# A change to a kernel

A Trainium2 kernel in raw Bass. Each change is traced through the code before it is run; then its result is given, and at the end why.

## The inputs

From the reference program:

~~~python
D_MODEL = 2048
BATCH = 1
SEQ = 256
DEPTH = 1
HEAD_DIM = 64
N_MIX_HEADS = D_MODEL // HEAD_DIM
A_HEADS = 3 * N_MIX_HEADS // 8
B_GROUPS = N_MIX_HEADS // 4
C_HEADS = N_MIX_HEADS - A_HEADS - B_GROUPS
A_WIDTH = A_HEADS * HEAD_DIM
B_WIDTH = B_GROUPS * HEAD_DIM
C_WIDTH = C_HEADS * HEAD_DIM
D_MIX = A_WIDTH + B_WIDTH + C_WIDTH
DILATED_PATTERNS = ((128, 1), (512, 4), (2048, 16))
BLOCK = 128
REL_BUCKETS = 32
REL_MAX_DISTANCE = 2048
CHUNK = 128
W_LORA = 64
A_LORA = 64
G_LORA = 256
C_LORA = W_LORA + A_LORA + G_LORA
C_IN_COLS = 3 * C_WIDTH + C_LORA
RWKV_GN_EPS = 64e-5
MEM_TOKENS = 256
MEM_HEADS = 4
MEM_HEAD_DIM = 128
MEM_INNER = MEM_HEADS * MEM_HEAD_DIM
D_FF = 5632
CONV_WIDTH = 3
IN_COLS = 3 * A_WIDTH + 2 * B_WIDTH + C_IN_COLS
NORM_EPS = 1e-6
NEG_INF = -1e30
DEPTH_2 = 2
HEAD_DIM_2 = 128
WINDOW = 128
RMS_EPS = 1e-6
NEG_INF_2 = -1e30
SWA_HEADS = 8
SWA_KV_HEADS = 2
SWA_WIDTH = SWA_HEADS * HEAD_DIM_2
SWA_KV_WIDTH = SWA_KV_HEADS * HEAD_DIM_2
def setup_inputs(seed=0):
    out = dict(first_inputs(seed))
    for name, value in second_inputs(seed + 1).items():
        if name != "x":
            out[name + "_2"] = value
    return out
def setup_inputs(seed=0):
    import zlib
    import numpy as np
    out = dict(_drawn_inputs(seed))
    spreads = {}
    factors = {'rwkv_a0': 3.366,
     'rwkv_k_k': 8.0,
     'rwkv_ln_bias': 8.0,
     'ffn_conv_b': 7.701,
     'norm_g_2': 8.0,
     'swa_sink_2': 8.0,
     'mla_q_norm_2': 8.0,
     'mla_w_uq_2': 3.237,
     'mla_kv_norm_2': 8.0,
     'diff_lambda_2': 2.766,
     'diff_subln_2': 8.0,
     'final_norm_2': 2.865}
    for name, (base, spread) in spreads.items():
        noise = np.random.default_rng([zlib.crc32(name.encode()), seed]).standard_normal(out[name].shape)
        drawn = base * np.exp(spread * noise) if base else spread * noise
        out[name] = jnp.asarray(drawn.astype(out[name].dtype))
    for name, factor in factors.items():
        out[name] = (out[name] * factor).astype(out[name].dtype)
    return out
~~~

## The kernel

This version passes the check below. Parts that the changes do not touch are left out, as marked.

~~~python
from contextlib import ExitStack
import math
import numpy as np
import concourse.bass as bass
from concourse import mybir
F32 = mybir.dt.float32
F32R = mybir.dt.float32r
I32 = mybir.dt.int32
ALU = mybir.AluOpType
ACT = mybir.ActivationFunctionType
AX = mybir.AxisListType
P = 128
S = 256
TB = S // P
D = 2048
KB = D // P
HD = 64
A_H, B_G, C_H = 12, 8, 12
A_W, B_W, C_W = A_H * HD, B_G * HD, C_H * HD
# ... lines 20 to 28 left out
LAYERS = 2
# ... lines 30 to 53 left out
        self.pe1, self.act1, self.dve1, self.pool1 = chain.n
    def __getitem__(self, name):
        return self.value[name]
class Stage:
# ... lines 58 to 60 left out
        self.n_cols, self.units, self.kb, self.n = n_cols, units, kb, kb * n_cols
# ... lines 62 to 68 left out
    def unit(self, g):
        return self.U + self.units * g
    def parity(self, g):
# ... lines 72 to 88 left out
def lanes_of(n_lanes, lengths):
    left, jobs, nxt = [0] * n_lanes, [[] for _ in range(n_lanes)], 0
# ... lines 91 to 99 left out
def hybrid_two_blocks(nc, I, out):
    with ExitStack() as ctx:
# ... lines 102 to 107 left out
        h_hi, h_lo = h_both[:, 0], h_both[:, 1]
# ... lines 109 to 111 left out
        w_hi = sb("w_hi", [P, 2, 2048], F32R)
        w_lo = sb("w_lo", [P, 2, 2048], F32R)
# ... lines 114 to 116 left out
        arena = sb("arena", [P, ARENA])
# ... lines 118 to 125 left out
        PS = ctx.enter_context(nc.psum_tensor("PS", [P, 8, 512], F32))
# ... lines 127 to 134 left out
        def sp_(at, *dims):
            return view(spare, at, dims)
        def rw(at, *dims):
            return view(raw_flat, at, dims)
        def ar(at, *dims):
            return view(arena, at, dims)
        def sd(at, *dims):
            return view(side, at, dims)
# ... lines 143 to 153 left out
        CAT = 12032
# ... lines 155 to 179 left out
        hi_made, lo_made, unit_used, act_evac, dve_evac, squared, gained = (
# ... lines 181 to 214 left out
        ST2 = []
        for layer in range(LAYERS):
# ... lines 217 to 225 left out
        class Group:
            def __init__(self, st, c, i=None):
                self.st, self.c, self.i = st, c, i
                self.parity = st.parity(c)
                if st.wide is not None:
                    self.bank = st.wide_bank(c)
                self.first = st.unit(c)
                self.g = self.plus(2, c)
            def plus(self, by, k):
                return k if self.i is None else self.i * by + k
            def unit(self, k):
                return self.plus(2 * self.st.units, self.first + k)
            def slot_filled(self, j):
                return self.plus(8 * self.st.units, 16 * ((self.first + j) // 4 + 1))
            def number(self, k):
                return self.plus(2, self.st.G + self.c + k)
        def end_of(st):
            return Group(st, st.groups - 1)
        def load_units(sp, q, first=0, end=None):
            st = q.st
            for j in range(first, end or st.units):
                slot = (q.first + j) % 4
# ... lines 248 to 254 left out
                sp.dma_start(dst, src).then_inc(landed[slot], 16)
# ... lines 256 to 258 left out
        def split_hi(act, q, j):
            st, slot = q.st, (q.first + j) % 4
            if st is ST_UP:
                act.wait_ge(right_landed[slot], q.plus(32, 16 * (q.c + 1)))
            act.wait_ge(landed[slot], q.slot_filled(j))
            if q.first + j >= 2:
                act.wait_ge(unit_used, q.unit(j - 1))
            act.activation(w_hi[:, slot % 2, :st.n], raw[:, slot, :st.n], ACT.Copy).then_inc(hi_made, 1)
        def split_lo(dve, q, j):
            st, slot = q.st, (q.first + j) % 4
            dve.wait_ge(hi_made, q.unit(j + 1))
            dve.tensor_tensor(w_lo[:, slot % 2, :st.n], raw[:, slot, :st.n], w_hi[:, slot % 2, :st.n].bitcast(F32),
                              ALU.subtract).then_inc(lo_made, 1)
        def evac_scalar(act, q):
            act.wait_ge(unit_used, q.unit(q.st.units))
            q.st.scalar_evac(act, q)
        def evac_vector(dve, q):
            dve.wait_ge(unit_used, q.unit(q.st.units))
            q.st.vector_evac(dve, q)
        def group_scalar(act, q, before=None, made=0):
# ... lines 279 to 289 left out
        def group_vector(dve, q, before=None, made=0, between=iter(())):
# ... lines 291 to 321 left out
        def products_scalar(act, st, before=None, made=0, more=False, opening=None, ahead=None, ends=True):
# ... lines 323 to 329 left out
        def products_vector(dve, st, before=None, made=0, more=False, opening=None, ahead=None, scale=iter(())):
# ... lines 331 to 341 left out
        def three_pass(pe, ps, l_hi, l_lo, r_hi, r_lo, start, stop, skip=False):
            pe.matmul(ps, l_hi, r_hi, start=start, stop=False, skip_group_check=skip)
            pe.matmul(ps, l_hi, r_lo, start=False, stop=False, skip_group_check=skip)
            return pe.matmul(ps, l_lo, r_hi, start=False, stop=stop, skip_group_check=skip)
        def multiply(pe, q, j, row=None, ready=None):
            st, bank, slot = q.st, (2 * q.parity, 2 * q.parity + 1), (q.first + j) % 2
            if j == 0 and st.G + q.c >= 2:
                late = 0 if st.wide == 0 and q.c == 0 and q.i is None else -1
                pe.wait_ge(act_evac, q.number(late))
                pe.wait_ge(dve_evac, q.number(late))
            pe.wait_ge(lo_made, q.unit(j + 1))
            if ready:
                ready()
            wh = w_hi[:, slot, :st.n].rearrange("p (k n) -> p k n", k=st.kb)
            wl = w_lo[:, slot, :st.n].rearrange("p (k n) -> p k n", k=st.kb)
            end = st.units * st.kb - 1
            last = None
            if st.tok:
                c0, n = st.tok
                at_once = bool(st.ch)
                for t in range(TB):
                    for k in range(st.kb):
                        kk = j * st.kb + k
                        o = PS[:, bank[1], t * n:(t + 1) * n] if at_once else PS[:, bank[t], :n]
                        hi, lo = st.left(kk) if st.left else (h_hi[:, kk, :], h_lo[:, kk, :])
# ... lines 367 to 371 left out
            if st.wide is not None:
                c0, n = st.ch
                for c in range(n // P):
# ... lines 375 to 380 left out
                    for k in range(st.kb):
                        kk = j * st.kb + k
                        pe.matmul(sums, wh[:, k, cs], h_both[:, :, kk, :], start=kk == 0, stop=False, skip_group_check=True)
                    for k in range(st.kb):
                        kk = j * st.kb + k
                        last = pe.matmul(sums[:, 0, :], wl[:, k, cs], h_hi[:, kk, :], start=False, stop=kk == end,
                                         skip_group_check=True)
            elif st.ch:
                c0, n = st.ch
                for c in range(n // P):
                    for k in range(st.kb):
                        kk = j * st.kb + k
                        o = PS[:, bank[c // 2], (c % 2) * S:(c % 2 + 1) * S]
                        cs = slice(c0 + c * P, c0 + (c + 1) * P)
# ... lines 395 to 400 stand in the diff
            for g in range(1 if opening else 0, st.groups):
                for j in range(st.units):
                    multiply(pe, Group(st, g), j, row if g == 1 and j == 0 else None)
                    yield
        def size(ap):
            return int(np.prod(ap.shape[1:]))
        def plain_evac(st, dst_a, dst_b):
            def scalar(act, q):
                d = dst_a(q.g)
                act.activation(d, PS[:, 2 * q.parity, :size(d)], ACT.Copy).then_inc(act_evac, 1)
            def vector(dve, q):
                d = dst_b(q.g)
                dve.tensor_copy(d, PS[:, 2 * q.parity + 1, :size(d)]).then_inc(dve_evac, 1)
            st.scalar_evac, st.vector_evac = scalar, vector
        def scaled_evac(st, dst_a, dst_b, scale):
            def scalar(act, q):
                d = dst_a(q.g)
                act.wait_ge(scale.pool, scale["rstd"])
                act.activation(d, PS[:, 2 * q.parity, :size(d)], ACT.Copy, scale=scale.rstd[:, 0:1]).then_inc(act_evac, 1)
            def vector(dve, q):
                d = dst_b(q.g)
                dve.wait_ge(scale.pool, scale["rstd"])
                dve.tensor_scalar(d, PS[:, 2 * q.parity + 1, :size(d)], scale.rstd[:, 1:2], None, ALU.mult)\
                   .then_inc(dve_evac, 1)
            st.scalar_evac, st.vector_evac = scalar, vector
        def scaled_to_channels(st, at, blk0, scale):
            def half(g, b):
                return blocks_in(arena[:, bass.ds(g * 1024 + (at + blk0 * S + 512 * b), 512)], 2)
            def scalar(act, q):
                act.activation(half(q.g, 0), blocks_in(PS[:, 2 * q.parity, :], 2), ACT.Copy).then_inc(act_evac, 1)
            def vector(dve, q):
# ... lines 432 to 434 left out
                dve.wait_ge(act_evac, q.number(1))
                dve.tensor_tensor(half(q.g, 0), half(q.g, 0), row, ALU.mult).then_inc(dve_evac, 1)
# ... lines 437 to 447 left out
        def scaled_wide_evac(st, dst, scale):
# ... lines 449 to 451 left out
            def scalar(act, q):
                act.activation(blocks_in(dst(q.g), n), wide_sums(q, 0, 0, n), ACT.Copy).then_inc(act_evac, 1)
            def vector(dve, q):
                d = blocks_in(dst(q.g), n)
                dve.wait_ge(act_evac, q.number(1))
# ... lines 457 to 459 left out
                dve.tensor_tensor(d, d, scale.row.unsqueeze(1).to_broadcast([P, n, S]), ALU.mult).then_inc(dve_evac, 1)
            st.scalar_evac, st.vector_evac = scalar, vector
        def wide_evac(st, dst):
            n = st.ch[1] // P
            def scalar(act, q):
                act.activation(blocks_in(dst(q.g), n), wide_sums(q, 0, 0, n), ACT.Copy).then_inc(act_evac, 1)
            def vector(dve, q):
                d = blocks_in(dst(q.g), n)
                dve.wait_ge(act_evac, q.number(1))
                dve.tensor_tensor(d, d, wide_sums(q, 1, 0, n), ALU.add).then_inc(dve_evac, 1)
# ... lines 470 to 476 left out
        def bc_scalar(act, q):
            act.activation(ar(Z_C, 512), PS[:, 2 * q.parity, :], ACT.Copy).then_inc(act_evac, 1)
        def bc_vector(dve, q):
            dve.tensor_copy(z_b[:, :, 768:1024], PS[:, 2 * q.parity + 1, :].rearrange("p (t n) -> p t n", t=TB))\
               .then_inc(dve_evac, 1)
# ... lines 482 to 484 left out
        def vb_scalar(act, q):
            bank = PS[:, 2 * q.parity, :]
            act.activation(z_v[:, 0, 512:768], bank[:, 0:256], ACT.Copy)
            act.activation(z_b[:, 0, 0:256], bank[:, 256:512], ACT.Copy).then_inc(act_evac, 1)
        def vb_vector(dve, q):
            bank = PS[:, 2 * q.parity + 1, :]
            dve.tensor_copy(z_v[:, 1, 512:768], bank[:, 0:256])
            dve.tensor_copy(z_b[:, 1, 0:256], bank[:, 256:512]).then_inc(dve_evac, 1)
# ... lines 493 to 497 left out
        def sandwich(st, ssq4, sums0):
# ... lines 499 to 502 left out
            def scalar(act, q):
                bank = PS[:, 2 * q.parity, :]
                act.activation(chunk(squares, 0, q.g), bank, ACT.Square, accum_out=ssq4[:, 0, bass.ds(q.g, 1)])
                act.activation(chunk(cat, 0, q.g), bank, ACT.Copy).then_inc(act_evac, 1)
            def vector(dve, q):
                bank = PS[:, 2 * q.parity + 1, :]
                dve.tensor_tensor(chunk(y, 1, q.g), bank, ga(q.g), ALU.mult)
                dve.tensor_copy(chunk(cat, 1, q.g), bank).then_inc(dve_evac, 1)
            def scalar_end(act, q):
                act.wait_ge(dve_evac, q.number(1))
                act.activation(chunk(squares, 1, q.g), chunk(cat, 1, q.g), ACT.Square,
                               accum_out=ssq4[:, 1, bass.ds(q.g, 1)]).then_inc(squared, 1)
            def vector_end(dve, q):
                dve.wait_ge(act_evac, q.number(1))
                dve.tensor_tensor(chunk(y, 0, q.g), chunk(cat, 0, q.g), ga(q.g), ALU.mult).then_inc(gained, 1)
            def scalar_last(act, q):
                act.wait_ge(first_rows, st.early)
                scalar(act, q)
                act.wait_ge(unit_used, q.unit(q.st.units))
# ... lines 522 to 525 left out
            def vector_rest(dve):
                q = end_of(st)
                dve.tensor_tensor(chunk(y, 1, q.g), PS[:, 2 * q.parity + 1, :], ga(q.g), ALU.mult).then_inc(dve_evac, 1)
                dve.wait_ge(dve_evac, q.number(1))
            st.scalar_evac, st.vector_evac, st.scalar_end, st.vector_end = scalar, vector, scalar_end, vector_end
            st.scalar_last, st.vector_last, st.vector_rest = scalar_last, vector_last, vector_rest
        def sandwich_in_place(st, ssq4, sums0):
# ... lines 533 to 536 left out
            def scalar(act, q):
                bank = PS[:, 2 * q.parity, :]
                act.activation(chunk(0, q.g), bank, ACT.Copy)
                act.activation(ar(FF_JUNK, 512), bank, ACT.Square, accum_out=ssq4[:, 0, bass.ds(q.g, 1)])\
                   .then_inc(act_evac, 1)
# ... lines 542 to 638 left out
        def quarters_ready(add):
            def ready(pe, k):
                if k % 4 == 0:
                    pe.wait_ge(add.dve, add[f"x{k // 4}"])
# ... lines 643 to 717 left out
        def turn_pair_tensor(pe, j, n, block, ready=None):
# ... lines 719 to 723 left out
            for k in (2 * n, 2 * n + 1):
                for t in range(TB):
                    at = ((k % 2) * 2 + t) * P
# ... lines 727 to 749 left out
        def opening_tensor(pe, st, j, block, ready=None):
# ... lines 751 to 759 left out
        def opening_scalar(act, st, j, gain=None, rows=iter(()), made=1):
# ... lines 761 to 772 left out
        def opening_vector(dve, st, j, gain=None, rows=iter(()), made=1):
# ... lines 774 to 785 left out
        def unscaled_opening_scalar(act, st, j, gain, squares=iter(()), made=1):
# ... lines 787 to 803 left out
        def unscaled_opening_vector(dve, st, j, gain, quarters=iter(()), made=1):
# ... lines 805 to 819 left out
        def rows_ready(nj):
            def ready(pe, k):
                if k in (0, 4, 8):
                    pe.wait_ge(nj.act, nj[f"a{k // 4}"])
                    pe.wait_ge(nj.dve, nj[f"b{k // 4}"])
# ... lines 825 to 829 left out
        def add_vector(dve, j, ssq, y=y):
# ... lines 831 to 844 left out
        def prepare_tensor(pe):
# ... lines 846 to 849 left out
            for n in range(CB // 2):
# ... lines 851 to 854 left out
                for k in range(2):
                    for t_ in range(TB):
                        at = (t_ * 2 + k) * P
# ... lines 858 to 875 left out
        def prepare_vector(dve):
            for n, k0 in enumerate(SHIFTS):
                diff, z = ar(CAT + (A_W + B_W) * (n % 2), 3, S), zc[:, k0:k0 + 3, :]
# ... lines 879 to 1037 left out
        def lane_of(name, banks, mem, mats, rr, sa, s1, solve, le):
            at_, first = mem
            return dict(name=name, chain=Chain(new, name), banks=banks, mats=mats, kk=at_(first, S), a=at_(first + S, S),
                        bt=at_(first + 2 * S, S), R=rr[0](rr[1], 2, P), SA=sa[0](sa[1], 2, P), S1=s1[0](s1[1], P),
                        X=solve[0](solve[1], 4, P), XT=solve[0](solve[1] + 512, 4, P),
                        U=solve[0](solve[1] + 1024, 4, P), L=le[0](le[1], S), E=le[0](le[1] + S, S),
# ... lines 1044 to 1072 left out
        def own(bank, c=0):
# ... lines 1074 to 1076 left out
        def block_views(j):
            lane, b = j.lane, j.b
            U = lane["U"]
            return (lane, *lane["banks"], zc[:, b, :], zc[:, CB + b, :], U[:, 0:2, :].rearrange("p i t -> p (i t)"),
                    U[:, 2:4, :].rearrange("p i t -> p (i t)"), slice(b * P, (b + 1) * P))
        def recur_tensor(pe, j):
            lane, A, B, r, k, u0, u1, bs = block_views(j)
            mats, X, XT, U, a, kk, bt = (lane[n] for n in ("mats", "X", "XT", "U", "a", "kk", "bt"))
# ... lines 1085 to 1189 left out
        def recur_scalar(act, j):
            lane, A, B, r, k, u0, u1, bs = block_views(j)
            XT, a, kk, bt, L, E = (lane[n] for n in ("XT", "a", "kk", "bt", "L", "E"))
# ... lines 1193 to 1248 left out
        def recur_vector(dve, j):
            lane, A, B, r, k, u0, u1, bs = block_views(j)
            mats, X, XT, U, a, kk, L, E = (lane[n] for n in ("mats", "X", "XT", "U", "a", "kk", "L", "E"))
# ... lines 1252 to 1351 left out
        def finish_tensor(pe, j, made, bank, at=0):
# ... lines 1353 to 1374 left out
        def finish_vector(dve, j, made, bank, mean, var, sq, vb_, at0=0, gates_made=None):
# ... lines 1376 to 1440 left out
        a_norm.kind, a_norm.lane, a_norm.ssq, a_norm.rstd = "norm", head_lanes[1], col(2), col(2)
# ... lines 1442 to 1519 left out
        def put_aside(dve, j):
# ... lines 1521 to 1524 left out
            for t_ in range(TB):
                at = t_ * P + (h % 2) * HD
# ... lines 1527 to 1532 left out
        def attention_norm_scalar(act, j):
# ... lines 1534 to 1536 left out
            act.activation(attention_junk(0), cat[:, 0, 0:A_W], ACT.Square, accum_out=j.ssq[:, 0:1]).then_inc(j.act, 1)
# ... lines 1538 to 1572 left out
        def rounds(n):
            for _ in range(n):
                yield
# ... lines 1576 to 1591 left out
                yield from finish_tensor(pe, j, j.made, j.lane["bank"])
# ... lines 1593 to 1621 left out
        ZT, ZTOK = 0, 4608
# ... lines 1623 to 1625 left out
        W_UQ, W_UKV, DIST, DISTM = 16128, 18432, 20480, 20992
        SINK, LAM, SUBLN, TRIG, INV, POS = 21504, 21512, 21768, 21896, 22024, 22056
        AV, AG, CQ, CKV, KR, BG, CV, CG = 0, 256, 1280, 1664, 1920, 1984, 2496, 3008
        def heads(lanes, n, name, pairs, scale, v, put, put_steps, bias=None, sink=None, put_act=""):
            jobs = []
# ... lines 1631 to 1639 left out
        LANE_BANKS = (2, 3, 0, 1, 4, 5, 6, 7)
        lanes = [dict(chain=Chain(new, f"lane{n}", ("pe", "act", "dve")), bank=LANE_BANKS[n], s=sp_(1024 * n, 512), p=sp_(1024 * n + 512, 512), nm=col(2),
# ... lines 1642 to 1645 left out
        local_lanes = [dict(chain=Chain(new, f"local{n}", ("pe", "act", "dve")), bank=4 + n, s=local_room(n)[0], p=local_room(n)[1], nm=col(2),
                            den=col(2), ex=col(2)) for n in range(4)]
        def on_lanes(jobs, picks, waits, lanes=lanes):
            per_lane = []
            for lane, picked in zip(lanes, picks):
                made = []
                for n, i in enumerate(picked):
                    job = jobs[i]
                    j = Steps(lane["chain"], pe=job["pe"], act=job["act"], dve=job["dve"])
                    j.job, j.lane, j.starts = job, lane, waits if n == 0 else None
                    job["steps"] = j
                    made.append(j)
                per_lane.append(made)
            return per_lane
        def head_tensor(pe, j):
            job, bank, s_, p_ = j.job, j.lane["bank"], j.lane["s"], j.lane["p"]
            if j.starts:
                j.starts(pe)
            else:
# ... lines 1665 to 1672 stand in the diff
                                     stop=m == len(job["pairs"]) - 1)
            last.then_inc(j.pe, 1)
            yield
            yield
            pe.wait_ge(j.act, j["exp1"])
            for kb in range(TB):
                for t_ in range(TB):
                    last = pe.transpose(PS[:, bank, (kb * TB + t_) * P:(kb * TB + t_ + 1) * P],
                                        p_[:, t_ * S + kb * P:t_ * S + (kb + 1) * P], ident[:, :])
# ... lines 1682 to 1685 left out
            for t_ in range(TB):
                for kb in range(TB):
                    last = pe.matmul(PS[:, bank, t_ * P:(t_ + 1) * P], s_[:, (kb * TB + t_) * P:(kb * TB + t_ + 1) * P],
                                     job["v"][:, kb, :], start=kb == 0, stop=kb == TB - 1)
# ... lines 1690 to 1842 left out
        def mem_starts(pe):
            pe.wait_ge(act_evac, ST_MEM_Q.G1)
            pe.wait_ge(dve_evac, ST_MEM_Q.G1)
# ... lines 1846 to 1853 left out
        def up_scalar(act, q):
            if q.c >= 2:
                act.wait_ge(gated_made, q.plus(2, q.c - 1))
            act.activation(rows_up[:, q.parity, :, :], wide_sums(q, 0), ACT.Copy).then_inc(act_evac, 1)
        up_scale = []
        def up_vector(dve, q):
            scale, = up_scale
            dve.wait_ge(act_evac, q.number(1))
# ... lines 1862 to 1865 left out
            dve.tensor_tensor(up, up, scale.row.unsqueeze(1).to_broadcast([P, 4, S]), ALU.mult).then_inc(dve_evac, 1)
        def conv_scalar(act, q):
            act.wait_ge(dve_evac, q.number(1))
# ... lines 1869 to 1885 left out
        def gate_scalar(act, q):
            act.wait_ge(taps, q.plus(4, 2 * q.c + 2))
            act.activation(conv[:, q.parity, 0:2, :], conv[:, q.parity, 0:2, :], ACT.Gelu_apprx_tanh).then_inc(gelu_made, 1)
        def gate_vector(dve, q):
            dve.wait_ge(gelu_made, q.plus(2, q.c + 1))
            dve.tensor_tensor(act_ff[:, bass.ds(q.g * (2 * S), 2 * S)],
                              conv[:, q.parity, 0:2, :].rearrange("p c n -> p (c n)"),
                              conv[:, q.parity, 2:4, :].rearrange("p c n -> p (c n)"), ALU.mult).then_inc(gated_made, 1)
# ... lines 1894 to 1945 left out
        def down_first_scalar(act):
            before = end_of(ST_UP)
            for j in range(ST_DOWN.units):
                act.wait_ge(gated_made, 2 * j + 2)
                if j == FF_EARLY // 4:
                    act.wait_ge(unit_used, ST_UP.U1)
                act.activation(down_hi(j), gated_blocks(j), ACT.Copy).then_inc(ff_hi, 1)
                split_hi(act, Group(ST_DOWN, 0), j)
# ... lines 1954 to 1960 left out
        def down_first_vector(dve):
            before = end_of(ST_UP)
            for j in range(ST_DOWN.units):
# ... lines 1964 to 1966 left out
                split_lo(dve, Group(ST_DOWN, 0), j)
                if j == 1:
                    evac_vector(dve, before)
                elif j == 2:
                    conv_vector(dve, before)
                elif j == 3:
                    gate_vector(dve, before)
                yield
        w_uq, w_ukv = ar(W_UQ, 3, 768), ar(W_UKV, 2, 1024)
# ... lines 1976 to 1984 stand in the diff
        places = Steps(Chain(new, "places"), pool="d0 d1", act="abs sin",
                       dve="dist far dist_far pos a0 a1 cos k0 k1 k2 r0 r1 over add0 under add1 clip")
        pos_f = col(TB)
        d_i = arena[:, DISTM:DISTM + TB * S].bitcast(I32)
        k_i = arena[:, POS:POS + 128].bitcast(I32)
        k_f = arena[:, POS + 128:POS + 256]
        turns = ar(TRIG, 128)
        def places_vector(dve):
# ... lines 1993 to 2011 left out
            dve.tensor_scalar(k_f, turns, 1 / (2 * math.pi), None, ALU.mult).then_inc(places.dve, 1)
# ... lines 2013 to 2025 left out
            dve.tensor_scalar(k_f, turns, math.pi, -2 * math.pi, ALU.is_gt, ALU.mult).then_inc(places.dve, 1)
            dve.wait_ge(places.dve, places["over"])
            dve.tensor_tensor(turns, turns, k_f, ALU.add).then_inc(places.dve, 1)
            dve.wait_ge(places.dve, places["add0"])
            dve.tensor_scalar(k_f, turns, -math.pi, 2 * math.pi, ALU.is_lt, ALU.mult).then_inc(places.dve, 1)
            dve.wait_ge(places.dve, places["under"])
            dve.tensor_tensor(turns, turns, k_f, ALU.add).then_inc(places.dve, 1)
            dve.wait_ge(places.dve, places["add1"])
            dve.tensor_scalar(turns, turns, 3.1415925, -3.1415925, ALU.min, ALU.max).then_inc(places.dve, 1)
            yield
            yield
        def places_scalar(act):
# ... lines 2038 to 2046 left out
            act.activation(turns, turns, ACT.Sin).then_inc(places.act, 1)
# ... lines 2048 to 2053 left out
        def kv_evac(st, scale):
            def scalar(act, q):
# ... lines 2056 to 2059 left out
                last.then_inc(act_evac, 1)
            def vector(dve, q):
                dve.wait_ge(scale.dve, scale["row"])
                dve.tensor_tensor(ar(ZT + 8 * S, 2, S), blocks_in(PS[:, 2 * q.parity, :], 2),
                                  scale.row.unsqueeze(1).to_broadcast([P, 2, S]), ALU.mult).then_inc(dve_evac, 1)
            st.scalar_evac, st.vector_evac = scalar, vector
        def out2_scalar(act, q):
            act.activation(y2[:, bass.ds(q.g * 512, 512)], PS[:, 2 * q.parity, :], ACT.Copy).then_inc(act_evac, 1)
        def out2_vector(dve, q):
            xs = x[:, 1, bass.ds(q.g * 512, 512)]
            dve.tensor_tensor(xs, xs, PS[:, 2 * q.parity + 1, :], ALU.add).then_inc(dve_evac, 1)
        def out2_vector_end(dve, q):
            dve.wait_ge(act_evac, q.number(1))
# ... lines 2073 to 2077 left out
        def out2_vector_last(dve, q):
            out2_vector_end(dve, q)
            dve.wait_ge(unit_used, q.unit(q.st.units))
# ... lines 2081 to 2084 left out
        def squares_of(layer):
            def scalar_end(act, q):
# ... lines 2087 to 2089 left out
                for t in (0, 1) if q.c == q.st.groups - 1 else (1, 0):
                    if t:
                        act.wait_ge(dve_evac, q.number(1))
# ... lines 2093 to 2099 left out
        for layer, st in enumerate(ST2):
# ... lines 2101 to 2117 left out
        L2 = []
        for layer in range(LAYERS):
            L2.append(dict(
# ... lines 2121 to 2125 left out
                diff=Steps(diff_chain, act="silu", pool="cg0 cg1 rstd", dve="mean n00 n01 n10 n11"),
# ... lines 2127 to 2204 left out
        def ranks_scalar(act, layer):
# ... lines 2206 to 2208 left out
            for (c0, nb, gname, dst), n in zip(RANKS, "qk"):
                wd = nb * P
                if n == "q":
                    act.wait_ge(act_evac, ST2[layer]["tok_end"].G1)
                    act.wait_ge(places.act, places["sin"])
                    for js in L2[layer]["local"][2:]:
                        act.wait_ge(js[-1].pe, js[-1]["mixed"])
                act.activation(ar(QR, wd), ztok[:, 0, c0:c0 + wd], ACT.Square,
                               accum_out=L2[layer][n + "ss"][:, 0:1]).then_inc(r.act, 1)
# ... lines 2218 to 2230 left out
            for blk in range(3):
# ... lines 2232 to 2234 left out
                act.activation(ar(QRT + blk * S, S), PS[:, turn_bank(b), 0:S], ACT.Copy).then_inc(r.act, 1)
        def ranks_vector(dve, layer):
            r = L2[layer]["ranks"]
            yield
            for (c0, nb, gname, dst), n in zip(RANKS, "qk"):
                wd, ss, rs = nb * P, L2[layer][n + "ss"], L2[layer][n + "rs"]
                if n == "q":
                    dve.wait_ge(dve_evac, ST2[layer]["tok_end"].G1)
                    dve.wait_ge(act_evac, ST2[layer]["tok_end"].G1)
                square_vector(dve, ztok[:, 1, c0:c0 + wd], ar(QR + 512, wd), ss).then_inc(r.dve, 1)
# ... lines 2245 to 2276 left out
        def ranks_gpsimd(pool, layer):
            r = L2[layer]["ranks"]
            for n in "qk":
                pool.wait_ge(r.dve, r[n + "mean"])
                power_minus_half(pool, L2[layer][n + "rs"], 2).then_inc(r.pool, 1)
# ... lines 2282 to 2285 left out
        def put_gated(g0):
            def put(dve, j, t_, ps, rden):
                h = j.job["h"]
                if j.job["name"] == "swa" and t_ == 0:
                    g = L2[j.job["layer"]]["gates"]
# ... lines 2291 to 2294 left out
        def put_diff(dve, j, t_, ps, rden):
            h, second = j.job["h"] // 2, j.job["h"] % 2
            d = diff_out[:, t_, h * P:(h + 1) * P]
# ... lines 2298 to 2301 left out
            first = j.job["mate"]["steps"]
            dve.tensor_tensor(rden, rden, L2[layer]["neg_lam"], ALU.mult).then_inc(j.dve, 1)
            dve.wait_ge(j.dve, j[f"lam{t_}"])
            dve.wait_ge(first.dve, first[f"put{t_}"])
            dve.scalar_tensor_tensor(out=d, in0=ps, scalar=rden, in1=d, op0=ALU.mult, op1=ALU.add).then_inc(j.dve, 1)
        def put_diff_scalar(act, j):
            h, second = j.job["h"] // 2, j.job["h"] % 2
            ssq = L2[j.job["layer"]]["ssq"]
# ... lines 2310 to 2320 stand in the diff
                pe.wait_ge(act_evac, st["c_vg"].G1)
                pe.wait_ge(dve_evac, st["c_vg"].G1)
                pe.wait_ge(small_in, 80 * (layer + 1))
                pe.wait_ge(places.dve, places["dist_far"])
                pe.wait_ge(g.act, g["exp"])
                pe.wait_ge(g.dve, g["subln"])
                pe.wait_ge(r.act, r["rc2"])
            def local_starts(pe):
                st = ST2[layer]
                pe.wait_ge(act_evac, st["kv"].G1)
                pe.wait_ge(dve_evac, st["kv"].G1)
# ... lines 2332 to 2334 left out
            swa = heads(lanes, 8, "swa", lambda h: [(zt2[:, h, :], zt2[:, 8 + h // 4, :])], SC,
                        lambda h: ztok[:, :, AV + (h // 4) * P:AV + (h // 4 + 1) * P], put_gated(AG), plain_put,
                        bias=lambda h: (dist_far, -slopes(8)[h] / SC), sink=lambda h: ar(SINK, 8)[:, h:h + 1])
            diff = heads(lanes, 8, "diff", lambda j: [(zt2[half_rows(j), 10 + j // 2, :], zt2[half_rows(j), 14 + j // 2, :])],
                         DSC, lambda j: ztok[:, :, CV + (j // 2) * P:CV + (j // 2 + 1) * P], put_diff, diff_put_steps,
                         bias=lambda j: (dist, -slopes(4)[j // 2] / DSC), put_act=" sq0 sq1")
            mla = heads(lanes, 4, "mla",
                        lambda h: [(mq[:, h, :], mk[:, h, :]), (qrt[half_rows(h), h // 2, :], krt[half_rows(h), :])],
                        (P + 64) ** -0.5, lambda h: mv[:, :, h * P:(h + 1) * P], put_gated(BG), plain_put)
            for a, b in zip(diff[0::2], diff[1::2]):
                b["mate"] = a
            latents = dict(kind="latents", name="latents", pe="q0 q1 k0 k1 v0 v1", act="q0c q1c k0c k1c", dve="v0c v1c")
            jobs = [latents] + diff + mla
            for job in swa + jobs:
                job["layer"] = layer
            for job in mla[1:]:
                job["idle"] = LATENT_ROUNDS
# ... lines 2352 to 2360 stand in the diff
            if j.starts:
                j.starts(pe)
            else:
                pe.wait_ge(j.dve, j.dve0)
            freed = None
            for n, n_k, wsrc, src, stride in (("q", 3, w_uq, cq_t, 192), ("k", 2, w_ukv, ckv_t, 256)):
# ... lines 2367 to 2390 left out
        def latents_scalar(act, j):
            for n, dst in (("q", MQ), ("k", MK)):
                for hp in range(2):
# ... lines 2394 to 2396 left out
                    act.activation(sd(dst + hp * 512, 512), PS[:, j.lane["bank"], :], ACT.Copy).then_inc(j.act, 1)
# ... lines 2398 to 2400 left out
            yield
        def latents_vector(dve, j):
            for _ in range(4):
                yield
                yield
            for t_ in range(TB):
# ... lines 2407 to 2413 stand in the diff
            pe.wait_ge(j.act, j["k1c"])
            pe.wait_ge(j.dve, j["v1c"])
        def lane_tensor(pe, j):
            for _ in range(j.job.get("idle", 0)):
                yield
            yield from (latents_tensor if j.job["kind"] == "latents" else head_tensor)(pe, j)
        def lane_scalar(act, j):
            for _ in range(j.job.get("idle", 0)):
                yield
            yield from (latents_scalar if j.job["kind"] == "latents" else head_scalar)(act, j)
        def lane_vector(dve, j):
            for _ in range(j.job.get("idle", 0)):
                yield
            yield from (latents_vector if j.job["kind"] == "latents" else head_vector)(dve, j)
        lanes2 = [second_heads(layer) for layer in range(LAYERS)]
        def lanes_end(made):
            return [m[-1] for m in made if m]
        def mixed_block(t_, k):
# ... lines 2432 to 2442 stand in the diff
                    last = pe.transpose(PS[:, MIXED_BANKS[n], at:at + P], mixed_block(t, k), ident[:, :])
            last.then_inc(j.pe, 1)
        def mixed_hi(act, j, n):
            act.wait_ge(j.pe, j[f"t{n}"])
            act.activation(h_hi[:, 2 * n:2 * n + 2, :].rearrange("p k n -> p (k n)"), PS[:, MIXED_BANKS[n], :], ACT.Copy)\
               .then_inc(j.act, 1)
        def mixed_lo(dve, j, n):
            dve.wait_ge(j.act, j[f"hi{n}"])
# ... lines 2451 to 2547 stand in the diff
        scaled_to_tokens(ST_MEM_V, v_mem, 0, n_mem)
        mem_rows = ar(0, TB, D)
        mem_squared = new("mem_squared")
        n_x, t_x = norm_job(), turn_job()
        t_out = turn_job()
# ... lines 2553 to 2559 left out
        n_l, t_l, t_mixed = [], [], []
        for layer in range(LAYERS):
            n_l.append(scale_job(add_ffn, L2_ROW, L2_TILE) if layer == 0 else rows_norm[layer - 1])
            t_l.append(turn_job())
            t_mixed.append(turn_job(single=False))
            rows_norm.append(scale_job(None, L2_ROW, L2_TILE) if layer < LAYERS - 1 else
                             summed_norm_job(dict(dve="sum mean out00 out01 out10 out11", pool="rstd")))
            evacuations(ST2[layer], n_l[layer])
        final = rows_norm[-1]
        final_gain = ar(W_UQ, D)
# ... lines 2570 to 2580 left out
        def out_opening_tensor(pe):
# ... lines 2582 to 2586 left out
            for u in range(4):
                pe.wait_ge(t_out.dve, t_out[f"lo{4 * u + 3}"])
# ... lines 2589 to 2643 left out
        def lanes_made(e, made):
            for j in lanes_end(made):
                e.wait_ge(j.dve, j.dve1)
        def mixer(e, recur, side, first=iter(())):
# ... lines 2648 to 2651 left out
        def outputs_ready(layer):
            def ready(pe, k):
                if k % 4 == 0:
                    pe.wait_ge(gained, 12 + 4 * (layer - 1) + k // 4 + 1)
# ... lines 2656 to 2700 left out
        def _(pe):
# ... lines 2702 to 2735 left out
            for layer in range(LAYERS):
                st = ST2[layer]
                ready = outputs_ready(layer) if layer else quarters_ready(add_ffn)
# ... lines 2739 to 3078 left out
~~~

## The check

Each version is built for the chip and then run in the instruction-level simulator with its race detector on. The run must end, and the outputs must be finite and agree with the reference within bounds. A version can fail by a data race, a semaphore race, a deadlock, NaN or inf, wrong values, a read of memory that it has not written, or a refusal by the build. The simulator fills memory that was never written with NaN and refuses most reads of bytes that still belong to an earlier tile.

## Change 1, to the kernel above

~~~diff
--- before.py
+++ after.py
@@ -395,6 +395,22 @@
                         last = three_pass(pe, o, wh[:, k, cs], wl[:, k, cs], h_hi[:, kk, :], h_lo[:, kk, :],
                                           kk == 0 and c % 2 == 0, kk == end, True)
             last.then_inc(unit_used, 1)
+        def multiply_rows(pe, q, j, t, ready=None):
+            st, bank, slot = q.st, 2 * q.parity + t, (q.first + j) % 2
+            if j == 0 and t == 0:
+                pe.wait_ge(act_evac, q.number(-1))
+                pe.wait_ge(dve_evac, q.number(-1))
+            pe.wait_ge(lo_made, q.unit(j + 1))
+            if ready:
+                ready()
+            wh = w_hi[:, slot, :st.n].rearrange("p (k n) -> p k n", k=st.kb)
+            wl = w_lo[:, slot, :st.n].rearrange("p (k n) -> p k n", k=st.kb)
+            for k in range(st.kb):
+                kk = j * st.kb + k
+                last = three_pass(pe, PS[:, bank, :st.n_cols], h_hi[:, kk, t * P:(t + 1) * P], h_lo[:, kk, t * P:(t + 1) * P],
+                                  wh[:, k, :], wl[:, k, :], kk == 0, kk == st.units * st.kb - 1)
+            if t == TB - 1:
+                last.then_inc(unit_used, 1)
         def products_tensor(pe, st, opening=None, row=None):
             if opening:
                 yield from opening
@@ -1665,8 +1681,7 @@
                 pe.wait_ge(j.dve, j.dve0)
             if job["name"] == "mla":
                 wait_latents(pe, job["layer"])
-                turns = t_mixed[job["layer"]]
-                pe.wait_ge(turns.dve, turns["lo3"])
+                diff_made(pe, job["layer"])
             for t_ in range(TB):
                 for m, (q, k) in enumerate(job["pairs"]):
                     last = pe.matmul(PS[:, bank, t_ * S:(t_ + 1) * S], q[:, t_ * P:(t_ + 1) * P], k, start=m == 0,
@@ -1976,9 +1991,9 @@
         uq4, ukv4 = (m.rearrange("p k (h n) -> p k h n", h=4) for m in (w_uq, w_ukv))
         dist, dist_far = ar(DIST, TB * S), ar(DISTM, TB * S)
         pos_i = arena[:, POS:POS + S + TB].bitcast(I32)
-        MQ, MK, MV, DIFF_JUNK = 2048, 3072, 6144, 7168
+        MQ, MK, MV, DIFF_JUNK = 3072, 7168, ZT, ZT + 1024
         CQT, CKVT, QR, ROT, TMP, QRT, KRT = (CAT + n for n in (0, 768, 1280, 1920, 2688, 3008, 3520))
-        DIFF = QR
+        DIFF, MV = QR, ROT
         trig = ar(TRIG, 2, TB, L2_HALF)
         y2 = ar(0, D)
         diff_out = ar(DIFF, TB, 512)
@@ -2310,11 +2325,15 @@
             if second:
                 for t_ in range(TB):
                     act.wait_ge(j.dve, j[f"put{t_}"])
-                    act.activation(sd(DIFF_JUNK + P * (4 * t_ + h), P), diff_out[:, t_, h * P:(h + 1) * P], ACT.Square,
+                    act.activation(ar(DIFF_JUNK + P * (4 * t_ + h), P), diff_out[:, t_, h * P:(h + 1) * P], ACT.Square,
                                    accum_out=ssq[:, 4 * t_ + h:4 * t_ + h + 1]).then_inc(j.act, 1)
         def diff_put_steps(h):
             return "lam0 put0 lam1 put1" if h % 2 else "put0 put1"
-        mq, mk, mv, qrt, krt = sd(MQ, 4, S), sd(MK, 4, S), sd(MV, TB, 512), ar(QRT, 2, S), ar(KRT, S)
+        mq, mk, mv, qrt, krt = sd(MQ, 4, S), sd(MK, 4, S), ar(MV, TB, 512), ar(QRT, 2, S), ar(KRT, S)
+        late_lanes = [dict(lanes[n], bank=(0, 1, 4, 5)[n], s=sp_(at, 512), p=sp_(at + 512, 512))
+                      for n, at in enumerate((2048, 3072, 6144, 7168))]
+        late_lanes += [dict(lanes[4 + n], bank=(6, 0, 1, 4)[n], s=ar(W_UQ + 1024 * n, 512), p=ar(W_UQ + 1024 * n + 512, 512))
+                       for n in range(4)]
         def second_heads(layer):
             def starts(pe):
                 st, g, r = ST2[layer], L2[layer]["gates"], L2[layer]["ranks"]
@@ -2352,9 +2371,10 @@
             L2[layer].update(latents=latents, diff_heads=diff,
                              local=on_lanes(swa, [[n, 4 + n] for n in range(4)], local_starts, local_lanes))
             DIFF_, MLA = 1, 9
-            picks = [[DIFF_ + 0, DIFF_ + 4], [DIFF_ + 1, DIFF_ + 5], [0, MLA], [MLA + 1], [DIFF_ + 2, DIFF_ + 6],
-                     [DIFF_ + 3, DIFF_ + 7], [MLA + 2], [MLA + 3]]
-            return on_lanes(jobs, picks, starts)
+            for n in (2, 3):
+                diff[n]["idle"] = 2
+            picks = [[DIFF_ + n, DIFF_ + 4 + n] for n in range(4)] + [[0, MLA], [MLA + 1], [MLA + 2], [MLA + 3]]
+            return on_lanes(jobs, picks, starts, late_lanes)
         LATENT_ROUNDS = 13
         def latents_tensor(pe, j):
             bank = j.lane["bank"]
@@ -2407,7 +2427,7 @@
                 yield
                 yield
                 dve.wait_ge(j.pe, j[f"v{t_}"])
-                dve.tensor_copy(sd(MV + 512 * t_, 512), PS[:, j.lane["bank"], :]).then_inc(j.dve, 1)
+                dve.tensor_copy(ar(MV + 512 * t_, 512), PS[:, j.lane["bank"], :]).then_inc(j.dve, 1)
             yield
         def wait_latents(pe, layer):
             j = L2[layer]["latents"]["steps"]
@@ -2432,11 +2452,10 @@
             return (ztok[:, t_, AG + k * P:AG + (k + 1) * P] if k < 8 else
                     diff_out[:, t_, (k - 8) * P:(k - 7) * P] if k < 12 else
                     ztok[:, t_, BG + (k - 12) * P:BG + (k - 11) * P])
-        MIXED_ROUND, MIXED_SPLIT = 2, 5
-        MIXED_BANKS = (6, 7, 6, 7, 6, 7, 4, 5)
+        MIXED_BANKS = (7, 7, 7, 7, 7, 5, 7, 5)
         def mixed_turn(pe, j, n):
-            if n in (2, 3):
-                pe.wait_ge(j.dve, j[f"lo{n - 2}"])
+            if n:
+                pe.wait_ge(j.dve, j[f"lo{n - 1 if n < 5 else n - 2 if n > 5 else 3}"])
             for k in (2 * n, 2 * n + 1):
                 for t in range(TB):
                     at = ((k % 2) * 2 + t) * P
@@ -2451,97 +2470,96 @@
             dve.tensor_tensor(h_lo[:, 2 * n:2 * n + 2, :].rearrange("p k n -> p (k n)"), PS[:, MIXED_BANKS[n], :],
                               h_hi[:, 2 * n:2 * n + 2, :].rearrange("p k n -> p (k n)").bitcast(F32),
                               ALU.subtract).then_inc(j.dve, 1)
+        def diff_made(e, layer):
+            for js in lanes2[layer][0:4]:
+                e.wait_ge(js[-1].dve, js[-1].dve1)
         def local_made(e, layer):
             for js in L2[layer]["local"]:
                 e.wait_ge(js[-1].dve, js[-1].dve1)
-        def free_lanes_made(e, layer):
-            for n in (0, 1, 4, 5):
-                j = lanes2[layer][n][-1]
-                e.wait_ge(j.dve, j.dve1)
         def mixed_tensor(pe, layer, j):
-            yield from rounds(MIXED_ROUND)
+            q = Group(ST2[layer]["out"], 0)
+            yield
             local_made(pe, layer)
-            for n in (0, 1):
+            for n in range(4):
                 mixed_turn(pe, j, n)
-            yield
-            yield
-            for n in (2, 3):
+                yield
+                if n == 2:
+                    multiply_rows(pe, q, 0, 0, ready=lambda: pe.wait_ge(j.dve, j["lo1"]))
+                if n == 3:
+                    multiply_rows(pe, q, 0, 1)
+                yield
+            yield from rounds(5)
+            d = L2[layer]["diff"]
+            for t in range(TB):
+                multiply_rows(pe, q, 1, t, ready=lambda: pe.wait_ge(j.dve, j["lo3"]))
+            yield
+            pe.wait_ge(d.dve, d["n11"])
+            for n in (4, 5):
                 mixed_turn(pe, j, n)
             yield
+            multiply_rows(pe, q, 2, 0, ready=lambda: pe.wait_ge(j.dve, j["lo5"]))
+            yield
+            yield
+            multiply_rows(pe, q, 2, 1)
+            yield
         def mixed_scalar(act, layer, j):
-            yield from rounds(MIXED_ROUND + 1)
-            for n in (0, 1):
+            q = Group(ST2[layer]["out"], 0)
+            split_hi(act, q, 0)
+            yield
+            yield
+            for n in range(4):
                 mixed_hi(act, j, n)
-            yield
-            yield
-            for n in (2, 3):
+                yield
+                yield
+            yield from rounds(3)
+            diff_made(act, layer)
+            split_hi(act, q, 1)
+            yield
+            yield
+            yield
+            for n in (4, 5):
                 mixed_hi(act, j, n)
-            yield from rounds(MIXED_SPLIT + 3)
-            free_lanes_made(act, layer)
-            split_hi(act, Group(ST2[layer]["out"], 0), 0)
+            split_hi(act, q, 2)
             yield
         def mixed_vector(dve, layer, j):
-            yield from rounds(MIXED_ROUND + 1)
-            for n in (0, 1):
+            q, ssq, d = Group(ST2[layer]["out"], 0), L2[layer]["ssq"], L2[layer]["diff"]
+            split_lo(dve, q, 0)
+            yield
+            yield
+            for n in range(4):
                 mixed_lo(dve, j, n)
-            yield
-            yield
-            for n in (2, 3):
-                mixed_lo(dve, j, n)
-            yield from rounds(MIXED_SPLIT)
-            ssq, d = L2[layer]["ssq"], L2[layer]["diff"]
+                yield
+                yield
+            yield from rounds(3)
             for job in L2[layer]["diff_heads"]:
                 dve.wait_ge(job["steps"].act, job["steps"].act1)
             dve.tensor_scalar(ssq, ssq, 1.0 / P, EPS, ALU.mult, ALU.add).then_inc(d.dve, 1)
-            yield
-            yield
+            split_lo(dve, q, 1)
             yield
             run(diff_rows(dve, layer))
-            split_lo(dve, Group(ST2[layer]["out"], 0), 0)
+            yield
+            yield
+            for n in (4, 5):
+                mixed_lo(dve, j, n)
+            split_lo(dve, q, 2)
             yield
         def mixed_opening_tensor(pe, layer, j):
-            st, d = ST2[layer]["out"], L2[layer]["diff"]
-            multiply(pe, Group(st, 0), 0, ready=lambda: pe.wait_ge(j.dve, j["lo1"]))
-            yield
             lanes_made(pe, lanes2[layer])
-            pe.wait_ge(d.dve, d["n11"])
-            for n in (4, 5):
-                mixed_turn(pe, j, n)
-            multiply(pe, Group(st, 0), 1, ready=lambda: pe.wait_ge(j.dve, j["lo3"]))
-            yield
             for n in (6, 7):
                 mixed_turn(pe, j, n)
-            multiply(pe, Group(st, 0), 2, ready=lambda: pe.wait_ge(j.dve, j["lo5"]))
-            yield
-            multiply(pe, Group(st, 0), 3, ready=lambda: pe.wait_ge(j.dve, j["lo7"]))
+            multiply(pe, Group(ST2[layer]["out"], 0), 3, ready=lambda: pe.wait_ge(j.dve, j["lo7"]))
             yield
         def mixed_opening_scalar(act, layer, j):
-            q = Group(ST2[layer]["out"], 0)
             lanes_made(act, lanes2[layer])
-            split_hi(act, q, 1)
-            yield
-            for n in (4, 5):
-                mixed_hi(act, j, n)
-            yield
-            split_hi(act, q, 2)
             for n in (6, 7):
                 mixed_hi(act, j, n)
-            yield
-            split_hi(act, q, 3)
+            split_hi(act, Group(ST2[layer]["out"], 0), 3)
             yield
         def mixed_opening_vector(dve, layer, j):
-            q = Group(ST2[layer]["out"], 0)
             lanes_made(dve, lanes2[layer])
-            split_lo(dve, q, 1)
-            yield
-            for n in (4, 5):
-                mixed_lo(dve, j, n)
-            yield
-            split_lo(dve, q, 2)
             for n in (6, 7):
                 mixed_lo(dve, j, n)
-            yield
-            split_lo(dve, q, 3)
+            split_lo(dve, Group(ST2[layer]["out"], 0), 3)
             yield
         n_mem, t_mem = scale_job(None, MEM_ROW, MEM_TILE, "sq1 mean", Chain(new, "mem_norm")), turn_job()
         scaled_to_channels(ST_MEM_K, K_MEM, 0, n_mem)
~~~

### Trace

Step 1. The hunks in order.
- `multiply_rows` is new: one row half of a unit, bank `2 * q.parity + t`, waits on `act_evac`, `dve_evac`, `lo_made`; `unit_used` only at t = 1.
- `head_tensor`: an MLA head waits for `diff_made`, not `turns["lo3"]`.
- Offsets: MQ 2048 to 3072, MK 3072 to 7168 (side). MV is set to ZT, then two lines later `DIFF, MV = QR, ROT`; DIFF_JUNK becomes ZT + 1024.
- Squares junk and `mv` move from `sd` to `ar`, the arena.
- `late_lanes`: banks 0, 1, 4, 5, 6, 0, 1, 4; four pairs of s/p in spare, four over W_UQ.
- `second_heads`: new picks; `diff[2]` and `diff[3]` idle 2 rounds.
- `latents_vector` copies V into `ar(MV + 512 * t_, 512)`.
- `MIXED_BANKS` is now (7, 7, 7, 7, 7, 5, 7, 5), with new `lo` waits in `mixed_turn`.
- `free_lanes_made` goes and `diff_made` comes; the mixed generators and openings are reordered.

Step 2. Do the matmuls in `multiply_rows` complete a unit once? For unit 0, t = 0 waits for both evacuations and `lo_made`, and runs `st.kb` blocks with start at kk = 0. t = 1 runs the same blocks in the next bank; PE keeps order, so its last matmul's increment covers both halves. Unit 1 and unit 2 start at nonzero kk with start False. Unit 3 is left to `multiply`, which has `j == 0` false and accumulates into the same banks `2 * q.parity` and `+ 1`. The closing call is `multiply(pe, Group(ST2[layer]["out"], 0), 3, ...)`. The parity for this stage is in left-out lines; only banks 2 and 3 are missing from the lane and mixed lists.

Step 3. Bank reuse in `mixed_turn`. n = 1 waits lo0, n = 2 lo1, n = 3 lo2, n = 4 lo3. n = 5 waits lo3 and uses bank 5, which diff lane 3 used; PE reaches it after d's n11, and n11 follows the DVE waits on all diff heads. n = 6 waits lo4 for bank 7, n = 7 waits lo5 for bank 5. Each bank's last reader is the matching `lo`, so these turns are ordered.

Step 4. MLA heads on banks 0, 1, 4 share them with diff lanes 0, 1, 2. The added `diff_made(pe, job["layer"])` stands before the first score matmul and covers `lanes2[layer][0:4]`. Bank 6 passes from latents to the first MLA head behind `wait_latents`. W_UQ scratch runs 16128 to 20224, over w_uq (16128 to 18432) and part of w_ukv (18432 to 20480); the latents have finished with both before any MLA head writes p, again by `wait_latents`.

Step 5. Weight slots. `split_hi` of unit 0 has slot 0 by `slot % 2` if `q.first` is even, unit 1 slot 1, unit 2 slot 0. Late diff lanes use spare 2048 to 4096 and 6144 to 8192. If spare covers w_hi then w_lo, these are slots 1 of both, and unit 1's split follows `diff_made(act, layer)`. The definition of spare is left out, but the sizes fit. Unit 2 needs unit 0 used, by the wait on `unit_used`.

Step 6. Side offsets. MQ takes 3072..4096 and MK 7168..8192. If side is h_both, turns 4 and 5 write h_hi 2048..3072 and h_lo 6144..7168, clear of both. Turns 6 and 7 reach 3072..4096 and 7168..8192 only after `lanes_made`.

Step 7. Now the arena, in numbers. CAT = 12032, so QR = 13312, ROT = 13952, TMP = 14720, QRT = 15040, KRT = 15552. `diff_out = ar(DIFF, TB, 512)` with DIFF = QR takes 1024 elements, 13312..14336. `mv = ar(MV, TB, 512)` with MV = ROT takes 13952..14976. QRT is clear of MV. Are DIFF and MV disjoint? No: 13952..14336, 384 elements per partition, belong to both. The earlier value `MV = ZT` is overwritten by the later assignment, and `latents_vector`, whose name lookup happens after both, uses ROT.

Step 8. Which data? On the diff side, t = 1 starts at 13824, so the shared part is t = 1, heads 1, 2 and 3. On the mv side it is key block 0, columns 0..383: V of MLA heads 0, 1, 2. Can the lifetimes be apart? MLA heads read `mv` after `diff_made`, which is after every `put_diff`. The mixed turns 4 and 5 read `diff_out` for k = 8..11 after the latents ran. So both sets are needed after both have been written, and one location cannot hold both. Whatever order DVE takes, at least one is wrong.

Step 9. A middle trip. `latents_vector` yields 8 rounds, then 2 more, and copies v0 at round 10: 13952..14464. `diff[2]` and `diff[3]` make h = 1 with idle 2, and the lane's next pair, `diff[6]` and `diff[7]`, makes h = 3; lanes 0 and 1 make h = 2 second. A put of h = 2 at t = 1 writes 14080..14208, and h = 3 writes 14208..14336. Puts after the copy replace V columns for MLA head 2; puts before it are replaced by V. `diff_rows` then normalises what stands there. The values are finite, initialised numbers of ordinary size.

Step 10. Does the race detector see it first? Both `put_diff` and the V copy are on DVE; whether a wait between them covers the puts is not traced here. PE reads of `mv` wait for v1c and for `diff_made`. `diff_rows` at about round 14 writes the shared bytes while MLA heads start around 13; PE waits on `d["n11"]` at round 15, and the V product comes after its scores and transposes, so PE's queue probably places it behind that wait. The ACT squares read `diff_out[:, 1, ...]` and the V copy does not name them; DVE's later waits on ACT results may cover these. The bodies are partly left out, so a race stays possible but unproven.

Step 11. Junk at ZT + 1024..2048 covers swa queries 4 to 7. `starts` waits for r's rc2, and `ranks_scalar` waits for local lanes 2 and 3; lanes 0 and 1 are read by PE earlier, and their scores are probably consumed by ACT before the squares. No failure is shown there.

Step 12. Weighing. The DIFF/MV overlap is certain on every schedule and corrupts diff output or MLA values that flow through the out projection into the result. An unordered access through the same overlap is the second possibility. The forecast is finite wrong values.

Verdict before the run: it gives wrong values (chance of passing: 6 in 100).

### Result

The version failed with a data race.

~~~text
RaceCondition: Single-core race (core 0)
WRITE(arena) without proper synchronization with prior op READ(arena) which is Activation instruction #908, but this WRITE is only synchronized with Activation instructions through #906.
Prior Instruction I-12983 : ACT Activation wait:S[lane1_dve]>=21 out=[dt.float32@arena_set+1792:[[22400, 128], [1, 128]], dt.float32@small_set+239:[[512, 128], [1, 1]]] in=[dt.float32@arena_set+14080:[[22400, 128], [1, 128]], 0, 1, 0] func=ActivationFunctionType.Square  update:S[lane1_act]++1
Current Instruction I-15827 : DVE TensorCopy wait:S[lane4_pe]>=5 out=[dt.float32@arena_set+13952:[[22400, 128], [1, 512]]] in=[dt.float32@PS_set+3072:[[4096, 128], [1, 512]]]  update:S[lane4_dve]++1
~~~

## Trying a fix

Step 7 found this overlap. The prior ACT Square reads `diff_out` at 14080..14208 (t = 1, h = 2); the current DVE TensorCopy writes V at 13952..14464, ordered only through Activation #906, not #908. `DIFF, MV = QR, ROT` replaced `MV = ZT`; restoring ZT separates the buffers.

~~~diff
--- before.py
+++ after.py
@@ -1994,5 +1994,5 @@
         MQ, MK, MV, DIFF_JUNK = 3072, 7168, ZT, ZT + 1024
         CQT, CKVT, QR, ROT, TMP, QRT, KRT = (CAT + n for n in (0, 768, 1280, 1920, 2688, 3008, 3520))
-        DIFF, MV = QR, ROT
+        DIFF = QR
         trig = ar(TRIG, 2, TB, L2_HALF)
         y2 = ar(0, D)
~~~

MV becomes ZT, so V takes 0..1024, the squares' junk 1024..2048 and `diff_out` 13312..14336: all disjoint. The new risk is the swa queries 0 to 3 in 0..1024. PE reads them in the local heads, and the V copy waits for a later PE product, so queue order likely covers them. `y2` takes the bytes after the out products. Hidden faults in the left-out schedule remain possible, but the change's own first assignment names this place. Chance of passing: 87 in 100.

The patched version passed the check.

The run bears out the overlap, and the patch cures it. It adds no wait and gives up no part of the change: V stays in the arena. That the swa queries 0 to 3 lie in 0..1024 rests on the left-out definition of `zt2`. The pass shows no fault there, but does not show which wait or queue order protects them, and the patched version was not run on a chip.

## Why change 1 failed

The passing kernel had V in the side buffer (`sd(MV, ...)`, from 6144), away from `diff_out` in the arena, so the V copy needed no order after the squares.

The rule comes from the message: a write on one engine must be ordered after another engine's earlier read of the same bytes. The architecture page of the Trainium skill adds that engines run in parallel and synchronize only through semaphores. A chip is exposed too: the square may read V.

The trace in hindsight. Steps 7 to 9 found the overlap and its numbers correctly. Step 10 went wrong: it let "DVE's later waits on ACT results" possibly cover the squares. Those waits stand in `mixed_vector`, as `dve.wait_ge(job["steps"].act, job["steps"].act1)`, after 2 + 8 + 3 = 13 yields. By step 9's own count the v0 copy comes after 10. The code that interleaves these generators is left out, but the message agrees with the count: had DVE taken those waits before the copy, the copy would have been ordered after #908. A wait behind the write on its queue cannot order the write.

The copy's own line before it, `dve.wait_ge(j.pe, j[f"v{t_}"])`, names no ACT counter of a diff lane.

Step 12 ranked wrong values first because the overlap corrupts on every schedule. Values are compared with the reference after the run, while the detector stops at the unordered pair. The trace named no other fault, and the patched version, which parts the two buffers, passed.

To carry over. When a change moves a buffer into a shared arena, add up both ranges; where they overlap, ask first whether both contents are needed after both have been written. If they are, as here, no wait helps and the buffers must be parted. Otherwise look for an order, by a direct wait or an explicit drain, or through other engines, that puts every earlier access to those bytes before the new write. Waits that come later on the writer's queue do not count.
